# A change to a kernel

A Trainium2 kernel in raw Bass. Each change is traced through the code before it is run; then its result is given, and at the end why.

## The inputs

From the reference program:

~~~python
D_MODEL = 2048
BATCH = 1
SEQ = 512
DEPTH = 1
HG_HEADS = 8
HG_HEAD_DIM = 128
HG_WIDTH = HG_HEADS * HG_HEAD_DIM
ML_HEADS = 4
ML_QK_DIM = 128
ML_V_DIM = 256
ML_QK_WIDTH = ML_HEADS * ML_QK_DIM
ML_V_WIDTH = ML_HEADS * ML_V_DIM
ML_CONV = 4
CHUNK = 64
D_FF = 5632
FFN_CONV = 3
EPS = 1e-6
SPLIT_SIZES = (HG_WIDTH, HG_WIDTH, HG_WIDTH, HG_WIDTH, 2 * ML_QK_WIDTH, ML_V_WIDTH, ML_V_WIDTH, ML_HEADS, ML_HEADS, D_MODEL, D_MODEL)
IN_WIDTH = sum(SPLIT_SIZES)
FG_OFFSET = sum(SPLIT_SIZES[:8])
kernel_name = "hybrid_hgrn2_mlstm_convffn_block"
_drawn_inputs = setup_inputs
def setup_inputs(seed: int = 0) -> dict:
    key = jax.random.key(seed)
    ks = jax.random.split(key, 24)
    f32 = jnp.float32
    def nrm(k, shape, scale):
        return jax.random.normal(k, shape, f32) * scale
    def gains(k, shape):
        return 1.0 + nrm(k, shape, 0.05)
    b_in = nrm(ks[6], (DEPTH, IN_WIDTH), 0.02)
    b_in = b_in.at[:, FG_OFFSET:FG_OFFSET + ML_HEADS].add(jnp.linspace(3.0, 6.0, ML_HEADS, dtype=f32))
    return {
        "x": nrm(ks[0], (BATCH, SEQ, D_MODEL), 1.0),
        "norm_mix_pre": gains(ks[1], (DEPTH, D_MODEL)),
        "norm_mix_post": gains(ks[2], (DEPTH, D_MODEL)),
        "norm_ffn_pre": gains(ks[3], (DEPTH, D_MODEL)),
        "norm_ffn_post": gains(ks[4], (DEPTH, D_MODEL)),
        "w_in": nrm(ks[5], (DEPTH, D_MODEL, IN_WIDTH), D_MODEL ** -0.5),
        "b_in": b_in,
        "hg_lb_logits": nrm(ks[7], (DEPTH + 1, HG_WIDTH), 0.1),
        "hg_norm": gains(ks[8], (DEPTH, HG_WIDTH)),
        "ml_conv_w": nrm(ks[9], (DEPTH, ML_CONV, 2 * ML_QK_WIDTH), ML_CONV ** -0.5),
        "ml_conv_b": nrm(ks[10], (DEPTH, 2 * ML_QK_WIDTH), 0.02),
        "ml_norm": gains(ks[11], (DEPTH, ML_V_WIDTH)),
        "w_up_a": nrm(ks[12], (DEPTH, HG_WIDTH, D_MODEL), HG_WIDTH ** -0.5),
        "w_up_b": nrm(ks[13], (DEPTH, ML_V_WIDTH, D_MODEL), ML_V_WIDTH ** -0.5),
        "w_out": nrm(ks[14], (DEPTH, D_MODEL, D_MODEL), D_MODEL ** -0.5),
        "ffn_w_gate": nrm(ks[15], (DEPTH, D_MODEL, D_FF), D_MODEL ** -0.5),
        "ffn_w_up": nrm(ks[16], (DEPTH, D_MODEL, D_FF), D_MODEL ** -0.5),
        "ffn_conv_w": nrm(ks[17], (DEPTH, FFN_CONV, D_FF), FFN_CONV ** -0.5),
        "ffn_conv_b": nrm(ks[18], (DEPTH, D_FF), 0.02),
        "ffn_w_down": nrm(ks[19], (DEPTH, D_FF, D_MODEL), D_FF ** -0.5),
    }
def setup_inputs(seed=0):
    import zlib
    import numpy as np
    out = dict(_drawn_inputs(seed))
    spreads = {}
    factors = {'hg_lb_logits': 6.629, 'ml_conv_b': 6.63, 'ffn_conv_b': 4.901}
    for name, (base, spread) in spreads.items():
        noise = np.random.default_rng([zlib.crc32(name.encode()), seed]).standard_normal(out[name].shape)
        drawn = base * np.exp(spread * noise) if base else spread * noise
        out[name] = __import__('jax').numpy.asarray(drawn.astype(out[name].dtype))
    for name, factor in factors.items():
        out[name] = (out[name] * factor).astype(out[name].dtype)
    return out
~~~

## The kernel

This version passes the check below. Parts that the changes do not touch are left out, as marked.

~~~python
from contextlib import ExitStack
import concourse.bass as bass
from concourse import mybir
ALU = mybir.AluOpType
ACT = mybir.ActivationFunctionType
AX = mybir.AxisListType
F32 = mybir.dt.float32
F32R = mybir.dt.float32r
ds = bass.ds
P = 128
D = 2048
T = 512
KT = D // P
TT = T // P
CHUNK = 64
HG_H, HG_W = 8, 1024
ML_H, ML_V, ML_W = 4, 256, 1024
FF = 5632
FT = FF // P
FG = 4
EPS = 1e-6
SCALE = float(P) ** -0.5
C_Q, C_F, C_I, C_G, C_QK, C_V, C_O, C_IG, C_GA, C_GB = 0, 1024, 2048, 3072, 4096, 5120, 6144, 7168, 7176, 9224
U = 2048
RING = 2
NU_F, NU_Q, NU_I, NU_GA, NU_G, NU_QK, NU_V, NU_GB, NU_O, NU_UP, NU_OUT = 8, 8, 8, 16, 8, 8, 8, 16, 8, 16, 20
U_I = 0
U_F = U_I + NU_I
U_Q = U_F + NU_F
U_GA = U_Q + NU_Q
U_G = U_GA + NU_GA
U_QK = U_G + NU_G
U_V = U_QK + NU_QK
U_GB = U_V + NU_V
U_O = U_GB + NU_GB
U_UP = U_O + NU_O
U_OUT = U_UP + NU_UP
U_FF = U_OUT + NU_OUT
FF_UNITS = 3 * FG
FF_STEPS = FT // FG
UNITS = U_FF + FF_UNITS * FF_STEPS + 4
HALVES = ((0, 1), (2, 3))
N_F, N_Q, N_GA, N_G, N_QK, N_GB, N_O = 0, 8, 16, 32, 40, 48, 64
PB = 0
PB_GATES = 56
PLB = 88
PHG = 104
PML = 112
PCB = 120
PCW = 128
PFB = 160
PFW0 = 204
PFW1 = 256
def build(nc, x, norm_mix_pre, norm_mix_post, norm_ffn_pre, norm_ffn_post, w_in, b_in, hg_lb_logits, hg_norm,
# ... lines 55 to 58 left out
    def ktiles(w):
        return w.rearrange("l (j p) n -> p (l j) n", p=P)
    w_in_d, w_out_d, w_gate_d, w_up_d, w_down_d = map(ktiles, (w_in, w_out, ffn_w_gate, ffn_w_up, ffn_w_down))
    up_a_d, up_b_d = ktiles(w_up_a), ktiles(w_up_b)
    def row_on_all(v, a, n):
        return v[0:1, a:a + n].broadcast_to([P, n])
    gates_d = nc.dram_tensor("merge_gates", (2, KT, P, T), F32).ap()
    with ExitStack() as ctx:
        def sb(name, shape, dt=F32):
            return ctx.enter_context(nc.sbuf_tensor(name, shape, dt))
        def sem(name):
            return ctx.enter_context(nc.semaphore(name))
# ... lines 71 to 78 left out
        KB = 256
        ARENA = 92 * KB + KB // 2
        with nc.sbuf_tensor("arena", [P, ARENA], F32) as t:
            arena = t
        with ExitStack() as over:
            def at(name, kb, dt=F32R):
                return over.enter_context(nc.sbuf_tensor(name, [P, kb * KB], dt))
            yb_hi, ya_hi, ya_lo, gap1, yb_lo = (at(n, 16) for n in ("yb_hi", "ya_hi", "ya_lo", "gap1", "yb_lo"))
        with ExitStack() as over:
            def at(name, kb, dt=F32R):
                return over.enter_context(nc.sbuf_tensor(name, [P, kb * KB], dt))
            at("gap2", 64)
            act_hi, act_lo = at("act_hi", 8), at("act_lo", 8)
        ctx.enter_context(nc.sbuf_tensor("arena_keep", [P, ARENA], F32))
        def tiles(t):
            return t[:, :].rearrange("p (j t) -> p j t", t=T)
        yb_lo_flat = yb_lo
        ya_hi, ya_lo, yb_hi, yb_lo, act_hi, act_lo = map(tiles, (ya_hi, ya_lo, yb_hi, yb_lo, act_hi, act_lo))
        def ar(kb, n):
            a = int(kb * KB)
            return arena[:, a:a + n]
        def f32(r):
            return r.bitcast(F32)
        n_x = ar(0, 2 * D).rearrange("p (s d) -> p s d", s=2)
        n_gain = ar(16, D)
        n_xn = ar(24, 2 * D).rearrange("p (s d) -> p s d", s=2)
        n_junk = ar(40, D)
        prow = ar(48, 3 * P).rearrange("p (s c) -> p s c", s=3)
        q_all = ar(0, HG_H * T).rearrange("p (h t) -> p h t", h=HG_H)
        f_all = ar(16, HG_H * T).rearrange("p (h t) -> p h t", h=HG_H)
        v_hg = ar(32, TT * HG_W).rearrange("p (n c) -> p n c", n=TT)
        W8 = HG_H * P
        hg_b, hg_on, hg_e1, hg_e2, hg_e3, hg_at, hg_ke0, hg_ke1, hg_sa, hg_sb = (
            ar(48 + 4 * i, W8) for i in range(10))
        hg_mask = ar(88, T)
        gate_a = ar(90, T)
        vbias_hg = hg_at
        def heads(t, h=HG_H):
            return t.rearrange("p (h c) -> p h c", h=h)
        qk_all = ar(48, 8 * T).rearrange("p (m t) -> p m t", m=8)
        v_ml = ar(64, TT * ML_W).rearrange("p (n c) -> p n c", n=TT)
        row_m, row_r2, row_b, row_a, row_w, row_r3, row_t = (arena[0:ML_H, i * T:(i + 1) * T] for i in range(7))
        ml_k, ml_q, ml_d, ml_kw = (ar(4 + 2 * i, T) for i in range(4))
        ml_sq = ar(4, ML_W)
        ml_c, ml_h = ar(80, ML_W), ar(88, ML_W)
        mask_row = arena[0:ML_H, 14 * KB:14 * KB + T]
        vbias_ml = ml_h
        wg_raw = ar(48, KT * P).rearrange("p (j n) -> p j n", j=KT)
        wg_hi, wg_lo = (yb_lo_flat[:, s * KT * P:(s + 1) * KT * P].rearrange("p (j n) -> p j n", j=KT) for s in range(2))
        COLS_WG = ((0, 32, 0), (32, 32, ML_H), (64, 64, 2 * ML_H))
        qk_pre = ar(80, T + 3)
        qk_conv = ar(83, T)
        g_act = ar(80, 2 * T).rearrange("p (s t) -> p s t", s=2)
        g_y = ar(84, T)
# ... lines 133 to 164 left out
        ps = ctx.enter_context(nc.psum_tensor("ps", [P, 8, 512], F32))
        def bank2(b, h):
            return ps[:, b:b + 2, :].rearrange("p b c -> p (b c)").rearrange("p (h c) -> p h c", h=h)
        hT_, hA_, hO_ = bank2(0, HG_H), bank2(2, HG_H), bank2(4, HG_H)
        mX, mN = bank2(0, ML_H), bank2(4, ML_H)
        mKQ = ps[:, 0, :].rearrange("p (h c) -> p h c", h=ML_H)
# ... lines 171 to 204 left out
        hg_scores_done, hg_scores_copied, hg_scores_masked, k_end_copied = (sem(n) for n in ("hg_scores_done", "hg_scores_copied", "hg_scores_masked", "k_end_copied"))
        hg_update0, hg_mid_state, hg_update1, hg_out_done, hg_new_state = (sem(n) for n in ("hg_update0", "hg_mid_state", "hg_update1", "hg_out_done", "hg_new_state"))
# ... lines 207 to 238 left out
        ZQ, ZM = D // 4, 5 * D // 8
        @block.sync
        def _(sp):
            def load(u, s, src):
                sp.wait_ge(lo_ready, u + 1)
                j, n = src.shape[1], src.shape[2]
                sp.dma_start(raw[:, s, :].rearrange("p (j n) -> p j n", j=j), src).then_inc(raw_loaded[s], 16)
                assert j * n == U
            def columns(first, units, w, c0, width=P):
                with sp.Fori(0, units // 2) as i:
                    for s in range(2):
                        load(first + 2 * i + s, s, w[:, :, ds(c0 + width * (2 * i + s), width)])
            def blocks(first, n, w, c0):
                with sp.Fori(0, n) as i:
                    for q in range(4):
                        load(first + 4 * i + q, q % 2, w[:, 4 * q:4 * q + 4, ds(c0 + 512 * i, 512)])
            def load_x(t):
                sp.wait_ge(xn_ready, t + 1)
                sp.dma_start(n_x[:, t % 2, :], x_d[t * P:(t + 1) * P, :]).then_inc(x_loaded[t % 2], 16)
            def load_i(i, q):
                load(U_I + 4 * i + q, q % 2, w_in_d[:, 4 * q:4 * q + 4, C_I + 512 * i:C_I + 512 * i + 512])
# ... lines 260 to 300 left out
        def _(pe):
# ... lines 302 to 305 left out
            def split_ready(u, part):
                if part == 0:
                    pe.wait_ge(hi_ready, u + 1)
                else:
                    pe.wait_ge(lo_ready, u + 1 + RING)
            def cm_unit(u, n, s, k_hi=h_hi, k_lo=h_lo):
                pe.wait_ge(cm_evac, n + 1)
                w = [t[:, s, :].rearrange("p (j n) -> p j n", j=KT) for t in (w_hi, w_lo)]
                split_ready(u, 0)
                for k in (k_hi, k_lo):
                    for j in range(KT):
                        pe.matmul(ps[:, 6 + s, :], w[0][:, j, :], k[:, j, :], start=(k is k_hi and j == 0), stop=False)
                split_ready(u, 1)
                for j in range(KT):
                    last = pe.matmul(ps[:, 6 + s, :], w[1][:, j, :], k_hi[:, j, :], start=False, stop=(j == KT - 1))
                last.then_inc(unit_done, 1)
            def cm_phase(first, n0, units):
                with pe.Fori(0, units // 2) as i:
                    for s in range(2):
                        cm_unit(first + 2 * i + s, n0 + 2 * i + s, s)
            def tm_products(b0, s, k_hi, k_lo, j0, nj, first, last, before, done, tiles=range(TT)):
                w = [t[:, s, :].rearrange("p (j n) -> p j n", j=nj) for t in (w_hi, w_lo)]
                for n in tiles:
                    if first:
                        before(n)
                    for j in range(nj):
                        tok = slice(n * P, n * P + P)
                        pe.matmul(ps[:, b0 + n, :], k_hi[:, j0 + j, tok], w[0][:, j, :], start=(first and j == 0), stop=False)
                        pe.matmul(ps[:, b0 + n, :], k_hi[:, j0 + j, tok], w[1][:, j, :], start=False, stop=False)
                        mm = pe.matmul(ps[:, b0 + n, :], k_lo[:, j0 + j, tok], w[0][:, j, :], start=False,
                                       stop=(last and j == nj - 1))
                    if last:
# ... lines 338 to 340 left out
            def tm_block(u0, evac, e0, done, between=None):
                for q in range(4):
                    if between:
                        between(q)
                    split_ready(u0 + q, 0)
                    split_ready(u0 + q, 1)
                    tm_products(0, q % 2, h_hi, h_lo, 4 * q, 4, q == 0, q == 3,
                                lambda n: pe.wait_ge(evac, e0 + n + 1), done)
            pe.wait_ge(consts, 2)
            def turn_tokens(rows, t, banks):
                pe.wait_ge(xn_ready, 2 + t + 1)
                for g in range(4):
                    pe.wait_ge(h_lo_ready, 4 * t + g + 1)
                    for k in range(4):
                        mm = pe.transpose(ps[:, banks[g], k * P:(k + 1) * P], rows[:, (4 * g + k) * P:(4 * g + k + 1) * P],
                                          ident[:, :])
                    mm.then_inc(turned, 1)
            def first_units(n, q):
                split_ready(q, 0)
                split_ready(q, 1)
                pe.wait_ge(h_lo_ready, 4 + 4 * n + 4)
                w = [t[:, q, :].rearrange("p (j n) -> p j n", j=4) for t in (w_hi, w_lo)]
                tok = slice(n * P, n * P + P)
                for j in range(4):
                    for a, b in ((h_hi, 0), (h_hi, 1), (h_lo, 0)):
                        mm = pe.matmul(ps[:, n, :], a[:, 4 * q + j, tok], w[b][:, j, :],
                                       start=(q == 0 and j == 0 and a is h_hi and b == 0), stop=False)
                if n == TT - 1:
                    mm.then_inc(unit_done, 1)
            for n in range(TT):
                turn_tokens(n_xn[:, n % 2, :], n, (4, 5, 6, 7))
                if n:
                    first_units(n - 1, 1)
                first_units(n, 0)
            first_units(TT - 1, 1)
            for q in (2, 3):
                split_ready(q, 0)
                split_ready(q, 1)
                tm_products(0, q % 2, h_hi, h_lo, 4 * q, 4, False, q == 3, None, tok_done)
            pe.wait_ge(h_lo_ready, 4 + 16)
            pe.wait_ge(prm_loaded, 16 * 11)
            pe.transpose(ps[:, 4, 0:128], prow[:, 0, :], ident[:, :])
            pe.transpose(ps[:, 4, 128:248], prow[0:120, 1, :], ident[0:120, 0:120])
            pe.transpose(ps[:, 4, 256:344], prow[0:88, 2, :], ident[0:88, 0:88]).then_inc(prm_turned, 1)
            tm_block(U_I + 4, tok_evac, 4, tok_done)
            cm_phase(U_F, N_F, NU_F)
            cm_phase(U_Q, N_Q, NU_Q)
            pe.wait_ge(tok_evac, 4 + 8)
            qd, ki, ke = heads(hg_e1), heads(hg_e2), heads(hg_e3)
            at_, ke0, ke1, sa, sb_, on = map(heads, (hg_at, hg_ke0, hg_ke1, hg_sa, hg_sb, hg_on))
            with pe.Fori(0, TT) as i:
                def unit(s):
                    cm_unit(U_GA + 4 * i + s, N_GA + 4 * i + s, s % 2)
                pe.wait_ge(hg_prepared, i + 1)
                pe.wait_ge(hg_out_kept, i + 1)
                for h in range(HG_H):
                    pe.transpose(hT_[:, h, :], ke[:, h, :], ident[:, :])
                pe.wait_ge(hg_new_state, i + 1)
                for h in range(HG_H):
                    mm = pe.matmul(hA_[:, h, :], ki[:, h, :], qd[:, h, :], start=True, stop=True)
                mm.then_inc(hg_scores_done, 1)
                unit(0)
                pe.wait_ge(k_end_copied, 2 * i + 2)
                for h in range(HG_H):
                    mm = pe.matmul(hT_[:, h, :], ke0[:, h, :], v_hg[:, ds(i, 1), h * P:(h + 1) * P], start=True, stop=True)
                mm.then_inc(hg_update0, 1)
                pe.wait_ge(hg_scores_masked, i + 1)
                pe.wait_ge(hg_out_copied, i + 1)
                for h in range(HG_H):
                    pe.matmul(hO_[:, h, :], at_[:, h, :], v_hg[:, ds(i, 1), h * P:(h + 1) * P],
                              start=(h % 4 == 0), stop=False, skip_group_check=True)
                for h in range(HG_H):
                    pe.matmul(hO_[0:CHUNK, h, :], qd[:, h, 0:CHUNK], sa[:, h, :], start=False, stop=False,
                                   skip_group_check=True)
                for h in range(HG_H):
                    mm = pe.matmul(hA_[:, h, :], ke1[:, h, :], v_hg[:, ds(i, 1), h * P:(h + 1) * P], start=True, stop=True)
                mm.then_inc(hg_update1, 1)
                unit(1)
                pe.wait_ge(hg_mid_state, i + 1)
                for h in range(HG_H):
                    mm = pe.matmul(hO_[CHUNK:P, h, :], qd[:, h, CHUNK:P], sb_[:, h, :], start=False, stop=True,
                                   skip_group_check=True)
                mm.then_inc(hg_out_done, 1)
                unit(2)
                pe.wait_ge(hg_normed, i + 1)
                for h in range(HG_H):
                    mm = pe.transpose(hT_[:, h, :], on[:, h, :], ident[:, :])
                mm.then_inc(hg_out_turned, 1)
                unit(3)
            cm_phase(U_G, N_G, NU_G)
            cm_phase(U_QK, N_QK, NU_QK)
            pe.wait_ge(wg_split, 1)
            pe.wait_ge(hg_out_kept, TT + 1)
            for k, (a, b) in enumerate(((wg_hi, h_hi), (wg_hi, h_lo), (wg_lo, h_hi))):
                for j in range(KT):
                    mm = pe.matmul(ps[:, 4, :], a[:, j, :], b[:, j, :], start=(k == 0 and j == 0), stop=(k == 2 and j == KT - 1))
            mm.then_inc(gates_done, 1)
            tm_block(U_V, tok_evac, 8, tok_done)
            def cols_of_rows(q):
                if q == 1:
                    pe.wait_ge(rows_exp, 3)
                    for n in range(TT):
                        for k, row in enumerate((row_a, row_w, row_r3)):
                            mm = pe.transpose(ps[:, 4, 12 * n + 4 * k:12 * n + 4 * k + 4], row[:, n * P:(n + 1) * P],
                                              ident[0:ML_H, 0:ML_H])
                    mm.then_inc(cols_turned, 1)
            tm_block(U_V + 4, tok_evac, 12, tok_done, cols_of_rows)
            pe.wait_ge(tok_evac, 4 + 16)
            kst, qst, sc, kw, c_old = (heads(t, ML_H) for t in (ml_k, ml_q, ml_d, ml_kw, ml_c))
            hm8 = heads(ml_h, 8)
            DEN, UN = (lambda h: slice(h, h + 1)), (lambda h: slice(4 + h, 5 + h))
            with pe.Fori(0, TT) as i:
                def unit(s):
                    cm_unit(U_GB + 4 * i + s, N_GB + 4 * i + s, s % 2)
# ... lines 455 to 475 left out
                for h in range(ML_H):
                    pe.matmul(mN[:, h, :], sc[:, h, :], v_ml[:, ds(i, 1), h * ML_V:(h + 1) * ML_V],
                              start=(h % 2 == 0), stop=False, skip_group_check=True)
                    pe.matmul(ps[:, 3, DEN(h)], sc[:, h, :], ones_col[:, 0:1], start=False, stop=False,
                              skip_group_check=True)
                    pe.matmul(mN[:, h, :], qst[:, h, :], c_old[:, h, :], start=False, stop=True, skip_group_check=True)
                    mm = pe.matmul(ps[:, 3, DEN(h)], qst[:, h, :], nstate[:, h:h + 1], start=False, stop=True,
                                   skip_group_check=True)
                mm.then_inc(ml_out_done, 1)
# ... lines 485 to 493 left out
            pe.wait_ge(y_lo, 1 + 8)
            with pe.Fori(0, 4) as i:
                for h in range(2):
                    pe.wait_ge(up_evac, 2 * i + h + 1)
# ... lines 498 to 542 left out
            first_hidden(1, 1)
            def mlp_step(i, first=False, halves=None):
                u0 = U_FF + FF_UNITS * i
                for f in range(1 if first else 0, FG):
# ... lines 547 to 585 left out
        def units_of(first, per):
            return lambda i, k: (first + per * i + k, first // 2 + (per // 2) * i + k // 2, k % 2)
        @block.scalar
        def _(act):
# ... lines 590 to 592 left out
            def split_hi(u, rnd, s):
                act.wait_ge(raw_loaded[s], 16 * rnd + 16)
                act.wait_ge(unit_done, u + 1)
                act.copy(w_hi[:, s, :], raw[:, s, :]).then_inc(hi_ready, 1)
            def turned_hi(t, banks, groups=range(4)):
                for g in groups:
                    act.wait_ge(turned, 8 + 4 * t + g + 1)
                    n = t % TT
                    act.copy(h_hi[:, 4 * g:4 * g + 4, n * P:(n + 1) * P],
                             ps[:, banks[g], :].rearrange("p (k t) -> p k t", k=4)).then_inc(h_hi_ready, 1)
            for t in range(TT):
# ... lines 604 to 617 left out
            def columns(first, units, evac):
                un = units_of(first, 2)
                with act.Fori(0, units // 2) as i:
                    for s in range(2):
                        split_hi(*un(i, s + 1))
                        act.wait_ge(unit_done, first + 2 * i + s + 1 + RING)
                        evac(2 * i + s, ps[:, 6 + s, :], s)
            def blocks(first, n):
                un = units_of(first, 4)
                with act.Fori(0, n) as i:
                    for q in range(4):
                        split_hi(*un(i, q + 1))
            def into(dst, func, col):
                def evac(m, bank, s):
                    act.activation(dst[:, ds(m, 1), :], bank, func, bias=prm[:, ds(col + m, 1)]).then_inc(cm_evac, 1)
                return evac
            columns(U_F, NU_F, into(f_all, ACT.Sigmoid, 8))
            def hg_prep(i):
                act.wait_ge(hg_scores_done, i + 1)
                act.activation(heads(hg_e3), f_all[:, :, ds(i * P, P)], ACT.Ln).then_inc(logf_ready, 1)
                act.wait_ge(logf_sums, i + 1)
                act.wait_ge(hg_out_done, i + 1)
                act.activation(hg_e1, hg_b, ACT.Exp).then_inc(exp_ready, 1)
                act.activation(hg_e2, hg_b, ACT.Exp, scale=-1.0).then_inc(exp_ready, 1)
                act.wait_ge(logf_to_end, i + 1)
                act.activation(hg_e3, hg_e3, ACT.Exp).then_inc(exp_ready, 1)
            def gate_unit(i, k, u0, n0, tmp, which):
                m = 4 * i + k
                act.wait_ge(unit_done, u0 + m + 1 + RING)
                act.wait_ge(gate_stored, 16 * (KT * which + m) + 16)
                act.activation(tmp, ps[:, 6 + k % 2, :], ACT.Sigmoid,
                               bias=prm[:, ds(PB_GATES + KT * which + m, 1)]).then_inc(cm_evac, 1)
                act.wait_ge(cm_evac, n0 + m + 3)
                act.dma_start(gates_d[which, ds(m, 1), :, :].rearrange("a p t -> p (a t)"), tmp).then_inc(gate_stored, 16)
            act.wait_ge(f_ready, NU_F)
            hg_prep(0)
            columns(U_Q, NU_Q, into(q_all, ACT.Silu, 0))
            un_ga = units_of(U_GA, 4)
            def hg_step(i, last):
                split_hi(*un_ga(i, 1))
                act.wait_ge(mem_zero, 2)
                act.wait_ge(hg_scores_done, i + 2)
                for a in (0, CHUNK):
                    act.copy(heads(hg_at)[a:a + CHUNK, :, a:a + CHUNK], hA_[a:a + CHUNK, :, a:a + CHUNK]).then_inc(hg_scores_copied, 1)
                for a, dst in ((0, hg_ke0), (CHUNK, hg_ke1)):
                    act.copy(heads(dst)[a:a + CHUNK, :, :], hT_[a:a + CHUNK, :, :]).then_inc(k_end_copied, 1)
                gate_unit(i, 0, U_GA, N_GA, gate_a, 0)
                split_hi(*un_ga(i, 2))
                gate_unit(i, 1, U_GA, N_GA, gate_a, 0)
                split_hi(*un_ga(i, 3))
                act.wait_ge(hg_out_done, i + 2)
                act.copy(heads(hg_on), hO_).then_inc(hg_out_copied, 1)
                act.wait_ge(hg_new_state, i + 2)
                act.wait_ge(hg_out_copied, i + 2)
                act.activation(hg_sb, hg_on, ACT.Square).then_inc(hg_squares, 1)
                if not last:
                    hg_prep(i + 1)
                gate_unit(i, 2, U_GA, N_GA, gate_a, 0)
                split_hi(*un_ga(i, 4))
                act.wait_ge(hg_out_turned, i + 1)
                act.copy(q_all[:, :, ds(i * P, P)], hT_).then_inc(hg_out_kept, 1)
                gate_unit(i, 3, U_GA, N_GA, gate_a, 0)
            with act.Fori(0, TT - 1) as i:
                hg_step(i, False)
            hg_step(TT - 1, True)
            def gating(func, col, y_part, n0):
                def evac(h, bank, s):
                    act.wait_ge(y_mul, n0 + h + 1)
                    act.activation(g_act[:, s, :], bank, func, bias=prm[:, ds(col + h, 1)]).then_inc(cm_evac, 1)
                    act.wait_ge(y_mul, n0 + h + 3)
                    act.copy(y_part[:, ds(h, 1), :].rearrange("p a t -> p (a t)"), g_y).then_inc(y_hi, 1)
                return evac
            columns(U_G, NU_G, gating(ACT.Silu, 24, ya_hi, 0))
            def evac_qk(m, bank, s):
                act.wait_ge(qk_conv_done, m + 1)
                act.activation(qk_pre[:, 3:3 + T], bank, ACT.Identity, bias=prm[:, ds(32 + m, 1)]).then_inc(cm_evac, 1)
                act.wait_ge(qk_conv_done, m + 2)
                act.activation(qk_all[:, ds(m, 1), :].rearrange("p a t -> p (a t)"), qk_conv, ACT.Silu).then_inc(qk_ready, 1)
            act.wait_ge(wg_loaded, 16 * len(COLS_WG))
            act.copy(wg_hi, wg_raw).then_inc(act_step, 1)
            columns(U_QK, NU_QK, evac_qk)
            un_v = units_of(U_V, 4)
# ... lines 700 to 711 left out
            def ml_prep(i):
                act.wait_ge(ml_scores_done, i + 1)
                act.wait_ge(ml_ms_ready, i + 1)
                act.activation(heads(ml_k, ML_H), qk_all[:, ML_H:2 * ML_H, ds(i * P, P)], ACT.Copy,
                               scale=SCALE).then_inc(ml_keys_ready, 1)
            ml_prep(0)
            un_gb = units_of(U_GB, 4)
            def ml_step(i, last):
# ... lines 720 to 732 left out
                act.wait_ge(ml_out_turned, i + 1)
                act.copy(qk_all[:, :, ds(i * P, P)], mOT).then_inc(ml_out_kept, 1)
                gate_unit(i, 3, U_GB, N_GB, gate_b, 1)
            with act.Fori(0, TT - 1) as i:
                ml_step(i, False)
            ml_step(TT - 1, True)
            act.wait_ge(gate_stored, 16 + 16 * 2 * KT)
            columns(U_O, NU_O, gating(ACT.Sigmoid, 48, yb_hi, 8))
            un_up = units_of(U_UP, 2)
            with act.Fori(0, 8) as i:
                split_hi(*un_up(i, 1))
                split_hi(*un_up(i, 2))
                for d in range(2):
                    act.wait_ge(m_ready, 2 * i + d + 1)
                    act.copy(h_hi[:, ds(2 * i + d, 1), :].rearrange("p a t -> p (a t)"), m_sum[:, d, :]).then_inc(m_hi, 1)
            un_out = units_of(U_OUT, 4)
            def out_square(i, n, halves=False):
                if halves:
                    if n % 2 == 0:
                        act.wait_ge(o_tok_done, 9 + n // 2 + 1)
                    else:
                        act.wait_ge(unit_done, U_OUT + 12 + 4 * (n // 2 + 1) + RING)
                elif n < TT - 1:
                    act.wait_ge(o_tok_done, 3 * i + n + 1)
                else:
                    act.wait_ge(unit_done, U_OUT + 4 * i + 4 + RING)
                act.wait_ge(o_sq, 4 * i + n + 1)
                act.activation(junk2[:, 0:512], ps[:, n, :], ACT.Square, accum_out=ss[:, ds(4 * n + i, 1)]).then_inc(o_sq, 1)
# ... lines 761 to 766 left out
            def x1_square(n):
                act.wait_ge(x1_ready, n + 1)
                act.wait_ge(o_sq, 1 + 12 + 2 * (n // 2) + 2)
                if n:
                    act.wait_ge(sq_done, TT + n)
                act.activation(junk2, x1[:, n, :], ACT.Square, accum_out=ss2[:, n:n + 1]).then_inc(sq_done, 1)
# ... lines 773 to 793 left out
            def final_squares(e, tiles=(0, 1)):
                half, d = e // 4, e % 4
                for k in tiles:
                    n = HALVES[half][k]
                    count = 2 * e + k
                    act.wait_ge(down_evac, 16 * FF_STEPS + count + 1)
                    if count:
                        act.wait_ge(fin_squares, count)
                    act.activation(z_junk, acc[:, n, 512 * d:512 * d + 512], ACT.Square,
                                   accum_out=ss[:, 4 * n + d:4 * n + d + 1]).then_inc(fin_squares, 1)
            def final_scale(n):
                act.wait_ge(fin_rstd_ready, n + 1)
                act.wait_ge(fin_gain_pool, 6 * (n // 2) + 2)
                act.activation(acc[:, n, 0:ZQ], acc[:, n, 0:ZQ], ACT.Copy, scale=rstd[:, n:n + 1]).then_inc(fin_scaled, 1)
            def mlp_step(i, first=False, last=False):
                u0 = U_FF + FF_UNITS * i
                for f in range(FG):
# ... lines 811 to 814 left out
                    act.wait_ge(ff_conv, FG * i + f + 1)
                    act.copy(ff_pad[:, 0, 2:2 + T], ps[:, bank, :]).then_inc(ff_gate, 1)
                    split_hi(*un_ff(i, 2 * f + 2))
                    act.wait_ge(ff_conv, FG * i + f + 2)
                    act.activation(ff_c, ff_c, ACT.Gelu_apprx_tanh).then_inc(ff_gelu, 1)
                    act.wait_ge(ff_mul, FG * i + f + 1)
                    act.copy(act_hi[:, f, :], ff_v).then_inc(ff_hi, 1)
                for d in range(4):
                    if last:
                        break
                    split_hi(*un_ff(i, 2 * FG + d + 1))
            mlp_step(0, first=True)
            with act.Fori(1, FF_STEPS - 1) as i:
                mlp_step(i)
            mlp_step(FF_STEPS - 1, last=True)
# ... lines 830 to 840 left out
        def _(pool):
# ... lines 842 to 846 left out
            def tile_rows(v):
                return v.rearrange("l (n p) -> (l n) p", p=P)
            taps = ffn_conv_w.rearrange("l k (n p) -> (l k) n p", p=P)
            rows = [(0, PB, tile_rows(b_in[:, 0:C_IG])), (0, PB_GATES, tile_rows(b_in[:, C_GA:C_GA + 2 * D])),
                    (0, PLB, tile_rows(hg_lb_logits)), (0, PHG, tile_rows(hg_norm)), (0, PML, tile_rows(ml_norm)),
                    (0, PCB, tile_rows(ml_conv_b)), (1, PCW - 128, ml_conv_w.rearrange("l k (n p) -> (l k n) p", p=P)),
                    (1, PFB - 128, tile_rows(ffn_conv_b)), (1, PFW0 - 128, taps[0, :, :]), (2, 0, taps[1, :, :]),
                    (2, FT, taps[2, :, :])]
            def power(n, a=0):
                return pool.tensor_tensor(rstd[:, a:a + n], ms[:, a:a + n], neg_half[:, 0:n], ALU.pow)
            pool.wait_ge(mem_zero, 1)
            for t in range(TT):
                pool.wait_ge(ms_ready, t + 2)
                pool.wait_ge(xn_ready, t + 2)
                power(1).then_inc(rstd_ready, 1)
                if t in (1, 2):
                    for tile, r0, src in rows[:6] if t == 1 else rows[6:]:
                        pool.dma_start(prow[r0:r0 + src.shape[0], tile, :], src).then_inc(prm_loaded, 16)
                if t == 3:
                    pool.dma_start(vbias_hg, row_on_all(b_in, C_I, HG_W)).then_inc(vbias_loaded, 16)
                    for k in range(2):
                        pool.dma_start(gbias[32 * k:32 * k + ML_H, :],
                                       b_in[0, C_IG + ML_H * k:C_IG + ML_H * (k + 1)].unsqueeze(1)).then_inc(gbias_loaded, 16)
            pool.memset(hg_ke0, 0.0)
            pool.memset(hg_ke1, 0.0)
            pool.memset(hg_mask, 1.0).then_inc(hg_mask_ready, 1)
            pool.wait_ge(hg_mask_ready, 1)
            pool.memset(hg_mask.rearrange("p (c k) -> p c k", k=CHUNK)[:, :, 0:1], 0.0).then_inc(hg_mask_ready, 1)
            pool.wait_ge(tok_evac, 4 + 8)
            pool.memset(hg_at, 0.0).then_inc(mem_zero, 1)
            for i in range(TT):
                pool.wait_ge(hg_scores_copied, 2 * i + 2)
                pool.affine_select(out=heads(hg_at), in_=heads(hg_at), compare_op=ALU.is_ge, fill=0.0, base=0,
                                   pattern=[[0, HG_H], [1, P]], channel_multiplier=-1).then_inc(hg_scores_masked, 1)
                pool.wait_ge(hg_ms_ready, i + 2)
                power(8).then_inc(hg_rstd_ready, 1)
            pool.wait_ge(hg_out_turned, TT)
            with nc.allow_non_contiguous_dma(reason="few columns of the gates"):
                for a, n, c in COLS_WG:
                    pool.dma_start(wg_raw[:, :, a:a + n], w_in_d[:, :, C_IG + c:C_IG + c + n]).then_inc(wg_loaded, 16)
            pool.wait_ge(y_lo, 1 + 8)
            pool.wait_ge(gate_stored, 16 + 16 * KT)
            pool.dma_start(vbias_ml, row_on_all(b_in, C_V, ML_W)).then_inc(vbias_loaded, 16)
            for i in range(TT):
                pool.wait_ge(ml_weights_ready, i + 1)
                pool.affine_select(out=heads(ml_d, ML_H), in_=heads(ml_d, ML_H), compare_op=ALU.is_ge, fill=0.0, base=0,
                                   pattern=[[0, ML_H], [1, P]], channel_multiplier=-1).then_inc(ml_weights_masked, 1)
                pool.wait_ge(ml_ms_ready, i + 2)
                power(4).then_inc(ml_rstd_ready, 1)
            pool.wait_ge(gate_stored, 16 + 16 * 2 * KT)
            pool.wait_ge(y_lo, 1 + 16)
            with pool.Fori(0, 4) as i:
                for s in range(2):
                    pool.wait_ge(mg_used, 2 * i + s + 1)
# ... lines 901 to 919 left out
            def final_add(n):
                pool.wait_ge(fin_scaled, n + 1)
                pool.tensor_tensor(acc[:, n, 0:ZQ], acc[:, n, 0:ZQ], x1[:, n, 0:ZQ], ALU.add).then_inc(fin_done_pool, 1)
            def final_gain(half, d):
                for k, n in enumerate(HALVES[half]):
                    pool.wait_ge(fin_squares, 8 * half + 2 * d + k + 1)
                    part = slice(512 * d, 512 * d + 512)
                    pool.tensor_tensor(acc[:, n, part], acc[:, n, part], z_gain[:, part], ALU.mult).then_inc(fin_gain_pool, 1)
            def final_power(n):
                pool.wait_ge(fin_ms_ready, n + 1)
                power(1, n).then_inc(fin_rstd_ready, 1)
# ... lines 931 to 941 left out
        def _(dve):
# ... lines 943 to 946 left out
            def split_lo(u, rnd, s):
                dve.wait_ge(hi_ready, u + 1)
                dve.tensor_tensor(w_lo[:, s, :], raw[:, s, :], f32(w_hi[:, s, :]), ALU.subtract).then_inc(lo_ready, 1)
            made = [0]
            def then(ins):
                made[0] += 1
                ins.then_inc(dve_step, 1)
                dve.wait_ge(dve_step, made[0])
# ... lines 955 to 957 left out
            def row_ms(t, total, a):
                dve.wait_ge(sq_done, t + 1)
                dve.tensor_scalar(ms[:, a:a + 1], total, 1.0 / D, EPS, ALU.mult, ALU.add).then_inc(ms_ready, 1)
            def row_scale(t, src, gain, to, a):
                dve.wait_ge(rstd_ready, t + 1)
                dve.scalar_tensor_tensor(out=to, in0=src, scalar=rstd[:, a:a + 1], in1=gain, op0=ALU.mult,
                                         op1=ALU.mult).then_inc(xn_ready, 1)
            def turned_lo(t, banks):
                n = t % TT
                for g in range(4):
                    dve.wait_ge(h_hi_ready, 4 * t + g + 1)
                    rows, tok = slice(4 * g, 4 * g + 4), slice(n * P, (n + 1) * P)
                    dve.tensor_tensor(h_lo[:, rows, tok], ps[:, banks[g], :].rearrange("p (k t) -> p k t", k=4),
                                      f32(h_hi[:, rows, tok]), ALU.subtract).then_inc(h_lo_ready, 1)
# ... lines 972 to 980 left out
            def columns(first, units, work):
                un = units_of(first, 2)
                with dve.Fori(0, units // 2) as i:
                    for s in range(2):
                        split_lo(*un(i, s + 1))
                        if work:
                            work(2 * i + s, s, i)
            def flat(t, m):
                return t[:, ds(m, 1), :].rearrange("p a t -> p (a t)")
            def f_affine(h, s, i):
                dve.wait_ge(cm_evac, N_F + h + 3)
                dve.tensor_scalar(flat(f_all, h), flat(f_all, h), omlb[:, ds(h, 1)], lb[:, ds(h, 1)], ALU.mult,
                                  ALU.add).then_inc(f_ready, 1)
# ... lines 994 to 1024 left out
            def chunks(t):
                return t.rearrange("p (c k) -> p c k", k=CHUNK)
            def hg_prep_b(i):
                dve.wait_ge(logf_ready, i + 1)
                dve.tensor_tensor_scan(hg_b[:, 0:T], hg_mask, hg_e3[:, 0:T], 0.0, ALU.mult, ALU.add)
                dve.tensor_tensor_scan(hg_b[:, T:2 * T], hg_mask, hg_e3[:, T:2 * T], 0.0, ALU.mult,
                                       ALU.add).then_inc(logf_sums, 1)
                dve.wait_ge(logf_sums, i + 1)
                dve.tensor_tensor(chunks(hg_e3), chunks(hg_b)[:, :, CHUNK - 1:CHUNK].broadcast_to([P, 2 * HG_H, CHUNK]),
                                  chunks(hg_b), ALU.subtract).then_inc(logf_to_end, 1)
            def hg_prep(i, with_q=True):
                dve.wait_ge(exp_ready, 3 * i + 3)
# ... lines 1037 to 1044 left out
                if with_q:
                    dve.scalar_tensor_tensor(out=heads(hg_e1), in0=q_all[:, :, ds(i * P, P)], scalar=-SCALE,
                                             in1=heads(hg_e1), op0=ALU.mult, op1=ALU.mult).then_inc(hg_prepared, 1)
            def first_q_dec(h, s, i):
                dve.wait_ge(cm_evac, N_Q + h + 3)
                dve.scalar_tensor_tensor(out=hg_e1[:, ds(h * P, P)], in0=flat(q_all, h)[:, 0:P], scalar=-SCALE,
                                         in1=hg_e1[:, ds(h * P, P)], op0=ALU.mult, op1=ALU.mult).then_inc(q_dec_first, 1)
            dve.memset(hg_sa, 0.0).then_inc(hg_new_state, 1)
            dve.wait_ge(hg_mask_ready, 2)
            hg_prep_b(0)
# ... lines 1055 to 1059 left out
            def hg_state(new, old, c, update):
                for h in range(HG_H):
                    ins = dve.scalar_tensor_tensor(out=heads(new)[:, h, :], in0=heads(old)[:, h, :], scalar=dec[:, h, c:c + 1],
                                                   in1=update[:, h, :], op0=ALU.mult, op1=ALU.add)
                return ins
            def hg_step(i, last):
                split_lo(*un_ga(i, 1))
                split_lo(*un_ga(i, 2))
                dve.wait_ge(hg_update0, i + 1)
                hg_state(hg_sb, hg_sa, 0, hT_).then_inc(hg_mid_state, 1)
                dve.wait_ge(hg_update1, i + 1)
                dve.wait_ge(hg_mid_state, i + 1)
                hg_state(hg_sa, hg_sb, 1, hA_).then_inc(hg_new_state, 1)
                split_lo(*un_ga(i, 3))
                dve.wait_ge(hg_squares, i + 1)
                dve.tensor_reduce(ss[:, 0:8], heads(hg_sb), AX.X, ALU.add).then_inc(hg_sums, 1)
                dve.wait_ge(hg_sums, i + 1)
                dve.tensor_scalar(ms[:, 0:8], ss[:, 0:8], 1.0 / P, EPS, ALU.mult, ALU.add).then_inc(hg_ms_ready, 1)
# ... lines 1078 to 1088 left out
            def gating(src, gain0, y_h, y_l, n0, cm0, slot_of):
                def work(h, s, i):
                    dve.wait_ge(cm_evac, cm0 + h + 3)
                    dve.wait_ge(y_lo, n0 + h + 1)
                    dve.scalar_tensor_tensor(out=g_y, in0=flat(src, slot_of(s, i)), scalar=prm[:, ds(gain0 + h, 1)],
                                             in1=g_act[:, s, :], op0=ALU.mult, op1=ALU.mult).then_inc(y_mul, 1)
                    dve.wait_ge(y_hi, n0 + h + 1)
                    dve.tensor_tensor(flat(y_l, h), g_y, f32(flat(y_h, h)), ALU.subtract).then_inc(y_lo, 1)
                return work
# ... lines 1098 to 1100 left out
            def qk_conv_tile(m, s, i):
                dve.wait_ge(cm_evac, N_QK + m + 3)
                dve.wait_ge(qk_ready, m + 1)
                dve.tensor_scalar(qk_conv, qk_pre[:, 3:3 + T], prm[:, ds(PCW + 24 + m, 1)], prm[:, ds(PCB + m, 1)],
                                  ALU.mult, ALU.add).then_inc(conv_tap, 1)
                for n, k in enumerate((2, 1, 0)):
                    dve.wait_ge(conv_tap, 3 * m + n + 1)
                    dve.scalar_tensor_tensor(out=qk_conv, in0=qk_pre[:, k:k + T], scalar=prm[:, ds(PCW + 8 * k + m, 1)],
                                             in1=qk_conv, op0=ALU.mult, op1=ALU.add)\
                        .then_inc(qk_conv_done if k == 0 else conv_tap, 1)
# ... lines 1111 to 1114 left out
            def ml_chunks(t):
                return t.rearrange("p (c k) -> p c k", k=P)
            def rows_max(c):
                span, end = slice(c * P, (c + 1) * P), slice((c + 1) * P - 1, (c + 1) * P)
                then(dve.tensor_tensor_scan(row_m[:, span], row_a[:, span], row_a[:, span], m_prev[:, c:c + 1], ALU.max,
                                            ALU.max))
                then(dve.tensor_tensor(m_prev[:, c + 1:c + 2], row_b[:, end], row_m[:, end], ALU.add))
# ... lines 1122 to 1146 left out
            def cols_step(q):
                if q == 3:
                    dve.wait_ge(cols_turned, 1)
                    dve.tensor_copy(cols.rearrange("p n k c -> p (n k c)"), ps[:, 4, 0:48])
# ... lines 1151 to 1158 left out
            def ml_state():
                for h in range(ML_H):
                    state = heads(ml_c, ML_H)[:, h, :]
                    dve.scalar_tensor_tensor(out=state, in0=state, scalar=decm[:, h:h + 1], in1=mX[:, h, :], op0=ALU.mult,
                                             op1=ALU.add)
                dve.tensor_tensor(nstate, nstate, decm, ALU.mult).then_inc(ml_sums_decayed, 1)
            def ml_step(i, last):
# ... lines 1166 to 1171 left out
                dve.tensor_copy(decm.unsqueeze(2), mR[:, :, P - 1:P])
                dve.tensor_tensor(heads(ml_q, ML_H), qk_all[:, 0:ML_H, ds(i * P, P)], mR, ALU.mult).then_inc(ml_queries_ready, 1)
                dve.tensor_tensor(heads(ml_kw, ML_H), mKT, col[:, 1, :].unsqueeze(2).broadcast_to([P, ML_H, P]),
                                  ALU.mult).then_inc(ml_weighted_keys, 1)
# ... lines 1176 to 1192 left out
                dve.wait_ge(ml_squares, i + 1)
                dve.tensor_reduce(ss[:, 0:4], heads(ml_sq, ML_H), AX.X, ALU.add).then_inc(den_step, 1)
                dve.wait_ge(den_step, 5 * i + 5)
                dve.tensor_scalar(ms[:, 0:4], ss[:, 0:4], 1.0 / ML_V, EPS, ALU.mult, ALU.add).then_inc(ml_ms_ready, 1)
# ... lines 1197 to 1232 left out
            def out_evac(i, n):
                dve.wait_ge(o_sq, 1 + 4 * i + n + 1)
                dve.tensor_tensor(x1[:, n, ds(512 * i, 512)], ps[:, n, :], g_post[:, ds(512 * i, 512)], ALU.mult)\
                    .then_inc(o_evac, 1)
# ... lines 1237 to 1244 left out
            def mix_ms(n):
                out_evac(3, n)
                then(dve.tensor_reduce(ms[:, n:n + 1], ss[:, 4 * n:4 * n + 4], AX.X, ALU.add))
                dve.tensor_scalar(ms[:, n:n + 1], ms[:, n:n + 1], 1.0 / D, EPS, ALU.mult, ALU.add).then_inc(mix_ms_ready, 1)
            def x1_rows(n):
                dve.wait_ge(mix_rstd_ready, n + 1)
                dve.wait_ge(o_evac, 4 + 12 + n + 1)
                dve.scalar_tensor_tensor(out=x1[:, n, :], in0=x1[:, n, :], scalar=rstd[:, n:n + 1], in1=x_rows[:, n, :],
                                         op0=ALU.mult, op1=ALU.add).then_inc(x1_ready, 1)
            def x1_norm(n):
                row_ms(TT + n, ss2[:, n:n + 1], 4 + n)
                row_scale(TT + n, x1[:, n, :], g_pre2, x_rows[:, n, :], 4 + n)
# ... lines 1257 to 1279 left out
            un_ff = units_of(U_FF, FF_UNITS)
            def mlp_step(i, first=False, last=False):
                u0 = U_FF + FF_UNITS * i
                for f in range(FG):
# ... lines 1284 to 1318 left out
            def down_tile(e, k):
                if k == 0:
                    dve.wait_ge(down_done, 12 * (FF_STEPS - 1) + e + 1)
                else:
                    dve.wait_ge(unit_done, UNITS - 8 + e + 1 + RING)
                n, d = HALVES[e // 4][k], e % 4
                part = acc[:, n, 512 * d:512 * d + 512]
                dve.tensor_tensor(part, part, ps[:, (4 if d % 2 == 0 else 0) + n, :], ALU.add).then_inc(down_evac, 1)
            def final_mean(n):
                dve.wait_ge(fin_squares, 8 * (n // 2) + 6 + n % 2 + 1)
                then(dve.tensor_reduce(ms[:, n:n + 1], ss[:, 4 * n:4 * n + 4], AX.X, ALU.add))
                dve.tensor_scalar(ms[:, n:n + 1], ms[:, n:n + 1], 1.0 / D, EPS, ALU.mult, ALU.add).then_inc(fin_ms_ready, 1)
                cols = slice(3 * 512, D)
                dve.wait_ge(z_gain_loaded, 16)
                dve.tensor_tensor(acc[:, n, cols], acc[:, n, cols], z_gain[:, cols], ALU.mult).then_inc(fin_gain_dve, 1)
            def final_rows(n):
                dve.wait_ge(fin_rstd_ready, n + 1)
                dve.wait_ge(fin_gain_dve, (1, 2, 5, 6)[n])
                dve.wait_ge(fin_gain_pool, (6, 6, 10, 10)[n])
                for cols in (slice(ZQ, ZM), slice(ZM, D)):
                    dve.scalar_tensor_tensor(out=acc[:, n, cols], in0=acc[:, n, cols], scalar=rstd[:, n:n + 1],
                                             in1=x1[:, n, cols], op0=ALU.mult, op1=ALU.add).then_inc(fin_done_dve, 1)
# ... lines 1341 to 1365 left out
_INS = ["x", "norm_mix_pre", "norm_mix_post", "norm_ffn_pre", "norm_ffn_post", "w_in", "b_in", "hg_lb_logits", "hg_norm",
        "ml_conv_w", "ml_conv_b", "ml_norm", "w_up_a", "w_up_b", "w_out", "ffn_w_gate", "ffn_w_up", "ffn_conv_w",
        "ffn_conv_b", "ffn_w_down"]
_OUT_SHAPE = (1, T, D)
def kernel(**inputs):
# ... lines 1371 to 1375 left out
    for name in _INS:
        a = np.ascontiguousarray(inputs[name])
        arrays[f"in_{name}"] = a
        args.append(nc.dram_tensor(f"in_{name}", a.shape, mybir.dt.from_np(a.dtype), kind="ExternalInput").ap())
    args.append(nc.dram_tensor("out", _OUT_SHAPE, F32, kind="ExternalOutput").ap())
# ... lines 1381 to 1384 left out
~~~

## The check

Each version is built for the chip and then run in the instruction-level simulator with its race detector on. The run must end, and the outputs must be finite and agree with the reference within bounds. A version can fail by a data race, a semaphore race, a deadlock, NaN or inf, wrong values, a read of memory that it has not written, or a refusal by the build. The simulator fills memory that was never written with NaN and refuses most reads of bytes that still belong to an earlier tile.

## Change 1, to the kernel above

~~~diff
--- before.py
+++ after.py
@@ -108,7 +108,7 @@
         f_all = ar(16, HG_H * T).rearrange("p (h t) -> p h t", h=HG_H)
         v_hg = ar(32, TT * HG_W).rearrange("p (n c) -> p n c", n=TT)
         W8 = HG_H * P
-        hg_b, hg_on, hg_e1, hg_e2, hg_e3, hg_at, hg_ke0, hg_ke1, hg_sa, hg_sb = (
+        hg_b, hg_on, hg_e1, hg_e2, hg_e3, hg_at, hg_ket, _, hg_sa, hg_sb = (
             ar(48 + 4 * i, W8) for i in range(10))
         hg_mask = ar(88, T)
         gate_a = ar(90, T)
@@ -387,8 +387,8 @@
             cm_phase(U_Q, N_Q, NU_Q)
             pe.wait_ge(tok_evac, 4 + 8)
             qd, ki, ke = heads(hg_e1), heads(hg_e2), heads(hg_e3)
-            at_, ke0, ke1, sa, sb_, on = map(heads, (hg_at, hg_ke0, hg_ke1, hg_sa, hg_sb, hg_on))
-            with pe.Fori(0, TT) as i:
+            at_, ket, sa, sb_, on = map(heads, (hg_at, hg_ket, hg_sa, hg_sb, hg_on))
+            for i in range(TT):
                 def unit(s):
                     cm_unit(U_GA + 4 * i + s, N_GA + 4 * i + s, s % 2)
                 pe.wait_ge(hg_prepared, i + 1)
@@ -400,10 +400,15 @@
                     mm = pe.matmul(hA_[:, h, :], ki[:, h, :], qd[:, h, :], start=True, stop=True)
                 mm.then_inc(hg_scores_done, 1)
                 unit(0)
-                pe.wait_ge(k_end_copied, 2 * i + 2)
+                pe.wait_ge(k_end_copied, i + 1)
+                pe.wait_ge(hg_scores_copied, 2 * i + 2)
                 for h in range(HG_H):
-                    mm = pe.matmul(hT_[:, h, :], ke0[:, h, :], v_hg[:, ds(i, 1), h * P:(h + 1) * P], start=True, stop=True)
-                mm.then_inc(hg_update0, 1)
+                    m0 = pe.matmul(hT_[:, h, :], ket[0:CHUNK, h, :], v_hg[0:CHUNK, i:i + 1, h * P:(h + 1) * P],
+                                   start=True, stop=True)
+                    m1 = pe.matmul(hA_[:, h, :], ket[CHUNK:P, h, :], v_hg[CHUNK:P, i:i + 1, h * P:(h + 1) * P],
+                                   start=True, stop=True)
+                m0.then_inc(hg_update0, 1)
+                m1.then_inc(hg_update1, 1)
                 pe.wait_ge(hg_scores_masked, i + 1)
                 pe.wait_ge(hg_out_copied, i + 1)
                 for h in range(HG_H):
@@ -412,9 +417,6 @@
                 for h in range(HG_H):
                     pe.matmul(hO_[0:CHUNK, h, :], qd[:, h, 0:CHUNK], sa[:, h, :], start=False, stop=False,
                                    skip_group_check=True)
-                for h in range(HG_H):
-                    mm = pe.matmul(hA_[:, h, :], ke1[:, h, :], v_hg[:, ds(i, 1), h * P:(h + 1) * P], start=True, stop=True)
-                mm.then_inc(hg_update1, 1)
                 unit(1)
                 pe.wait_ge(hg_mid_state, i + 1)
                 for h in range(HG_H):
@@ -659,8 +661,7 @@
                 act.wait_ge(hg_scores_done, i + 2)
                 for a in (0, CHUNK):
                     act.copy(heads(hg_at)[a:a + CHUNK, :, a:a + CHUNK], hA_[a:a + CHUNK, :, a:a + CHUNK]).then_inc(hg_scores_copied, 1)
-                for a, dst in ((0, hg_ke0), (CHUNK, hg_ke1)):
-                    act.copy(heads(dst)[a:a + CHUNK, :, :], hT_[a:a + CHUNK, :, :]).then_inc(k_end_copied, 1)
+                act.copy(heads(hg_ket), hT_).then_inc(k_end_copied, 1)
                 gate_unit(i, 0, U_GA, N_GA, gate_a, 0)
                 split_hi(*un_ga(i, 2))
                 gate_unit(i, 1, U_GA, N_GA, gate_a, 0)
@@ -867,8 +868,6 @@
                     for k in range(2):
                         pool.dma_start(gbias[32 * k:32 * k + ML_H, :],
                                        b_in[0, C_IG + ML_H * k:C_IG + ML_H * (k + 1)].unsqueeze(1)).then_inc(gbias_loaded, 16)
-            pool.memset(hg_ke0, 0.0)
-            pool.memset(hg_ke1, 0.0)
             pool.memset(hg_mask, 1.0).then_inc(hg_mask_ready, 1)
             pool.wait_ge(hg_mask_ready, 1)
             pool.memset(hg_mask.rearrange("p (c k) -> p c k", k=CHUNK)[:, :, 0:1], 0.0).then_inc(hg_mask_ready, 1)
~~~

### Trace

1. The diff, hunk by hunk.
 - The arena names: `hg_ke0, hg_ke1` become `hg_ket, _`. `hg_ket` sits at 48 + 24 = 72 KiB of the arena, and the slot at 76 is no longer named.
 - TensorE set-up: views `ket, sa, sb_, on`; `pe.Fori(0, TT)` becomes `for i in range(TT)`, unrolled four times.
 - TensorE update: waits on `k_end_copied` at `i + 1` and, newly, on `hg_scores_copied` at `2 * i + 2`. Half-height products then go into `hT_` (banks 0, 1) and `hA_` (banks 2, 3), with `hg_update0` and `hg_update1` both incremented there.
 - TensorE, lower down: the `ke1` products and their `hg_update1` increment, which stood after the `sa` products, are removed.
 - ScalarE: two half copies become one full copy of `hT_` to `hg_ket`, with one increment of `k_end_copied` per trip.
 - GpSimd: the two zero memsets of `hg_ke0` and `hg_ke1` are removed.

2. Is `hg_ket` written before it is read? ScalarE writes all 128 partitions and all 8 heads with `act.copy(heads(hg_ket), hT_)`. TensorE reads `ket[0:CHUNK]` and `ket[CHUNK:P]` only after `pe.wait_ge(k_end_copied, i + 1)`. At i = 0, 1, 3 the count after that trip's copy is 1, 2, 4, and the waits ask for 1, 2, 4. The memsets were needed for the unused halves of the old full-height operands, and no printed line reads those halves now.

3. Does removing the memsets disturb `mem_zero`? They carried no increment. The increment in that group comes from `pool.memset(hg_at, 0.0).then_inc(mem_zero, 1)`, which stays.

4. Are the new operands legal? The stationary slice is [64, 128] at partition 0 or 64, and the moving slice `v_hg[0:CHUNK, i:i + 1, h * P:(h + 1) * P]` is 64 partitions by 128 columns at the same start. The Trainium skill's TensorE page wants row tile starts at 0/32/64/96, which both satisfy. Each output is 128 fp32 columns, so heads 0 to 3 fill one bank and 4 to 7 the next.

5. Can the two row tiles collide in PSUM? `m0` for head h writes bank h // 4, and `m1` writes bank 2 + h // 4. The skill's PSUM page warns about different row tiles in one bank at the same time; here the banks are {0, 1} against {2, 3}, so the pairs stay disjoint. Each product has `start=True, stop=True`, so bits cleared for another head cost nothing.

6. Is `hA_` still being read when `m1` overwrites it? ScalarE copies the scores out in two instructions, each incrementing `hg_scores_copied`. TensorE waits for 2, 4, 6, 8 on the four trips, which covers both reads. For `hT_`, the `k_end_copied` wait covers the ScalarE read in the same way. The next trip's writes into `hA_` follow `pe.wait_ge(hg_new_state, i + 1)`: the initial increment makes 1 and each trip adds one, so trip 1 waits for the state update of trip 0.

7. Do the two increments cover all the products? `m0` and `m1` at loop exit are those of head 7. The skill says that matmuls complete in program order, so `hg_update0` covers every `hT_` product and `hg_update1` every `hA_` product. VectorE still waits for each at `i + 1`.

8. What else did the old place of `hg_update1` order? In the old code TensorE issued, in order, the `at_` products, the products `pe.matmul(hO_[0:CHUNK, h, :], qd[:, h, 0:CHUNK], sa[:, h, :], ...)`, then the `ke1` products with the increment. Completion in order therefore meant that every read of `hg_sa` had ended before `hg_update1` rose. VectorE's write `hg_state(hg_sa, hg_sb, 1, hA_)` stands behind `dve.wait_ge(hg_update1, i + 1)`.

9. What orders that write against the reads now? At trip 0, TensorE increments both update semaphores to 1, then meets `pe.wait_ge(hg_scores_masked, 1)` and `pe.wait_ge(hg_out_copied, 1)`, then eight `at_` products, then eight reads of `sa`. VectorE passes `hg_update0` at 1, writes `hg_sb` (increment of `hg_mid_state`), passes `hg_update1` at 1 and `hg_mid_state` at 1, and writes the eight heads of `hg_sa`. Neither wait depends on a TensorE instruction at or after the `sa` reads.

10. Could an earlier VectorE wait supply the order? `split_lo(*un_ga(i, 2))` waits on `hi_ready`, which ScalarE raises after `act.wait_ge(unit_done, u + 1)`. For u = U_GA + 4i + 2, and with evacuation of unit v waiting for v + 1 + RING, that means unit 4i + 0 is done. Thus `unit(0)`, issued before the updates, is covered and the `sa` products are not. `split_lo(*un_ga(i, 3))` comes after the state write.

11. Could the other direction be ordered instead, with TensorE's reads placed before the write by some wait of its own? `hg_scores_masked` comes from GpSimd after the score copies, and `hg_out_copied` concerns the previous trip's `hO_`. TensorE's later `pe.wait_ge(hg_mid_state, i + 1)` comes after the `sa` reads and says nothing about `hg_sa`. The question stays open in the code on every trip, including trip 3.

12. What happens in values? If VectorE gets there first, the first-half output uses the end-of-block state, a wrong result. At trip 0, `hg_sa` should still be the zeros of `dve.memset(hg_sa, 0.0)`. Either way, read and write of `hg_sa` are unordered.

13. Does unrolling change counts? `unit(s)` uses 4i + s with plain integers, and ScalarE already calls `hg_step(TT - 1, True)` with an integer. The waits ask for the same numbers. Parts of `hg_step` and `hg_prep` are left out; the printed VectorE sequence between `hg_update0` and `hg_new_state` is complete.

14. Weighing: operands, banks and copy counts hold. The moved `hg_update1` no longer stands behind the TensorE reads of `hg_sa`, so VectorE's rewrite of that buffer races with them on every trip, whatever the schedule. Wrong values could follow from the same fault, but the race detector should meet the unordered pair first. The forecast is a data race on `hg_sa`.

Verdict before the run: it fails with a data race (chance of passing: 4 in 100).

### Result

The version failed with a data race.

~~~text
RaceCondition: Single-core race (core 0)
WRITE(arena) without proper synchronization with prior op READ(arena) which is PE instruction #1308, but this WRITE is only synchronized with PE instructions through #1299.
Prior Instruction I-1401 :  PE Matmult out=[dt.float32@ps_set+2048:[[4096, 64], [1, 128]]] in=[dt.float32@arena_set+20480:[[23680, 128], [1, 128]], dt.float32@arena_set+14336:[[23680, 128], [1, 64]]] start_tensor_calc=False stop_tensor_calc=False tile_size=(128, 64) tile_position=(0, 0) 
Current Instruction I-8403 : DVE TensorScalarPtr wait:S[hg_mid_state]>=R[DVE_tmp_8390] out=[dt.float32@arena_set+20480:[[23680, 128], [1, 128]]] in=[dt.float32@arena_set+21504:[[23680, 128], [1, 128]], dt.float32@small_set+217:[[264, 128], [1, 1]], dt.float32@ps_set+1024:[[4096, 128], [1, 128]]] op0=AluOpType.mult reverse0=False op1=AluOpType.add reverse1=False apply_transpose=False is_tensor_scalar_addr=False is_scalar_tensor_tensor=True is_tensor_tensor_scan=False negate_second_output=False 
~~~

## Trying a fix

Steps 8 and 9 found this fault. PE #1308 reads `sa` at arena+20480 (head 0), eight `at_` products past #1299, the last `m1`; the DVE write I-8403 is ordered only through #1299. `hg_update1` must rise after the eighth `sa` product.

~~~diff
--- before.py
+++ after.py
@@ -409,5 +409,4 @@
                                    start=True, stop=True)
                 m0.then_inc(hg_update0, 1)
-                m1.then_inc(hg_update1, 1)
                 pe.wait_ge(hg_scores_masked, i + 1)
                 pe.wait_ge(hg_out_copied, i + 1)
@@ -416,6 +415,7 @@
                               start=(h % 4 == 0), stop=False, skip_group_check=True)
                 for h in range(HG_H):
-                    pe.matmul(hO_[0:CHUNK, h, :], qd[:, h, 0:CHUNK], sa[:, h, :], start=False, stop=False,
+                    mm = pe.matmul(hO_[0:CHUNK, h, :], qd[:, h, 0:CHUNK], sa[:, h, :], start=False, stop=False,
                                    skip_group_check=True)
+                mm.then_inc(hg_update1, 1)
                 unit(1)
                 pe.wait_ge(hg_mid_state, i + 1)
~~~

The increment now sits on head 7 of the `sa` products, so it follows all sixteen half-height products and all eight reads of `hg_sa`. It still rises once per trip, before `unit(1)`, behind the same two waits as in the passing kernel, so no new deadlock is expected. The single `hg_ket` copy and the merged updates stay. The remaining risk is a fault in the half-height row tiles, or in left-out lines, that the race hid. Chance of passing: 93 in 100.

The patched version passed the check.

The run confirms that the race is gone and that the half-height products and the single `hg_ket` copy pass; the patched version was not run on a chip. The patch cures the fault. It gives up the early release of `hg_update1`, so the `hg_sa` update again waits for the `at_` and `sa` products. Another place is a new semaphore on the last `sa` product, with a VectorE wait before `hg_state(hg_sa, hg_sb, 1, hA_)`.

## Why change 1 failed

A buffer may be overwritten by another engine only after a completion signal that follows its last read. In the first kernel the `ke1` products that carried `hg_update1` were issued after the `sa` products. The Trainium skill's TensorE page states that matmuls complete in program order, so the one increment covered those reads as well.

A chip is exposed too: the overview page says engines run independently unless a semaphore stands between them, so the first half-block could be multiplied by the new state (not run).

The trace in hindsight. The forecast before the run was right, and steps 8 and 9 decided it. The result settles the doubt of steps 9 to 11: neither the split waits nor `hg_mid_state` orders the write behind the reads. The values of step 12 were not tested in the failing version. Step 13 notes left-out parts of `hg_step`; the verdict did not rest on them. The patched version passed, which bears out the weighing of step 14 that operands, banks and copy counts hold.

To carry over. When a semaphore increment moves to an earlier matmul, list every operand read between its old and new places. Where the engine that waits on it overwrites one of them, check that some other wait orders that write after the read.
